# A change to a kernel

A Trainium2 kernel in Tile. Each change is traced through the code before it is run; then its result is given, and at the end why.

## The inputs

From the reference program:

~~~python
D_MODEL = 1024
BATCH = 1
SEQ = 256
DEPTH = 1
CHUNK = 64
MIX_WIDTH = D_MODEL
CONV_A_WIDTH = D_MODEL // 4
CONV_A_K = 3
CONV_B_WIDTH = D_MODEL // 4
CONV_B_K = 31
SB_HEAD_DIM = 64
SB_HEADS = (MIX_WIDTH - CONV_A_WIDTH - CONV_B_WIDTH) // SB_HEAD_DIM
SB_WIDTH = SB_HEADS * SB_HEAD_DIM
SB_BLOCK = 128
D_FF = 4 * D_MODEL
IN_COLS = 3 * CONV_A_WIDTH + 2 * CONV_B_WIDTH + 3 * SB_WIDTH
RMS_EPS = 1e-6
LN_EPS = 1e-5
DEPTH_2 = 2
N_A_LAYERS = DEPTH_2 // 2
N_B_LAYERS = DEPTH_2 - N_A_LAYERS
RET_HEADS = 4
RET_QK_DIM = D_MODEL // RET_HEADS
RET_V_DIM = 2 * RET_QK_DIM
RET_CHUNK = 128
DIFF_HEAD_DIM = 64
DIFF_HEADS = D_MODEL // (2 * DIFF_HEAD_DIM)
Q_BLOCK = 128
D_FF_2 = ((8 * D_MODEL // 3 + 127) // 128) * 128
CONV_WIDTH = 3
ROPE_BASE = 10000.0
EPS = 1e-6
_drawn_inputs = setup_inputs
def setup_inputs(seed=0):
    out = dict(first_inputs(seed))
    for name, value in second_inputs(seed + 1).items():
        if name != "x":
            out[name + "_2"] = value
    return out
def setup_inputs(seed=0):
    import zlib
    import numpy as np
    out = dict(_drawn_inputs(seed))
    spreads = {}
    factors = {'ln_b_b': 3.476,
     'a_norm_post_2': 2.74,
     'kv_norm_2': 3.876,
     'b_norm_pre_2': 5.746,
     'b_norm_post_2': 16.257,
     'b_subln_2': 14.965,
     'ffn_norm_post_2': 3.316}
    for name, (base, spread) in spreads.items():
        noise = np.random.default_rng([zlib.crc32(name.encode()), seed]).standard_normal(out[name].shape)
        drawn = base * np.exp(spread * noise) if base else spread * noise
        out[name] = __import__('jax').numpy.asarray(drawn.astype(out[name].dtype))
    for name, factor in factors.items():
        out[name] = (out[name] * factor).astype(out[name].dtype)
    return out
~~~

## The kernel

This version passes the check below. Parts that the changes do not touch are left out, as marked.

~~~python
import heapq
import math
from contextlib import ExitStack
import concourse.bass as bass
import concourse.tile as tile
from concourse import mybir
from concourse._compat import with_exitstack
from concourse.masks import make_identity
F32 = mybir.dt.float32
F32R = mybir.dt.float32r
BF16 = mybir.dt.bfloat16
AF = mybir.ActivationFunctionType
ALU = mybir.AluOpType
AX = mybir.AxisListType
PSUM = bass.MemoryType.PSUM
P = 128
S = 256
D = 1024
KD = D // P
EPS = 1e-6
LN_EPS = 1e-5
FF = 4 * D
FF2 = 2816
NF = FF // P
NF2 = FF2 // P
RH = 4
DH = 8
LAG = 5
TAIL = 7
RING = 8
RAWS = 3
KEEP = 5
WARM = 32
HALVED = 6
HELD_CHUNKS = 2
URGENT = 8
BIGS = 5
LAM_INIT = 0.8 - 0.6 * math.exp(-0.3)
GAINS = ["g_ffn", "g_final", "a_norm_pre_2", "a_norm_post_2", "ffn_norm_pre_2:0",
# ... lines 40 to 45 left out
GA0 = SUB0 + 1
NCH = GA0 + KD
SBW = 384
COS0, SIN0, DEC0, ONE0, TRI0 = 0, 256, 512, 2048, 2048 + 2 * SBW
NCONST = TRI0 + 2 * P
V_AFTER = 1
MIX_KT = [4, 5, 6, 7, 0, 2, 3, 1]
def lagged(n, first):
    d = 0
    for i in range(first, n + LAG):
        if i < n:
            yield "up", i
        while d <= i - LAG:
            yield "down", d
            d += 1
def plan():
    u = []
    def ws(w, c):
        u.append(("ws", w, c))
    def xs(w, c):
        for j in range(4):
            u.append(("xs", w, c, j))
    def kt(w, i):
        u.append(("kt", w, i))
# ... lines 70 to 116 left out
    def __init__(self):
        self.fired = False
        self.waiters = []
class Op:
    def __init__(self, flow, prio, cost, lag, calls):
        self.prio, self.cost, self.lag, self.calls = prio, cost, lag, calls
        self.end = Ev()
        self.done = Ev()
class Flow:
    def __init__(self):
        self.now = 0.0
        self.seq = 0
        self.heap = []
        self.free = {}
        self.queue = {}
    def at(self, t, kind, fn):
        self.seq += 1
        heapq.heappush(self.heap, (t, kind, self.seq, fn))
    def fire(self, ev):
        ev.fired = True
        for w in ev.waiters:
            self.at(self.now, 0, w)
        ev.waiters = []
    def spawn(self, gen):
        done = Ev()
        def step():
            while True:
                try:
                    ev = next(gen)
                except StopIteration:
                    self.fire(done)
                    return
                if isinstance(ev, Op):
                    ev = ev.done
                if not ev.fired:
                    ev.waiters.append(step)
                    return
        self.at(self.now, 0, step)
        return done
    def op(self, engine, prio, cost, calls, lag=160.0):
        o = Op(self, prio, cost, lag, calls)
        self.seq += 1
        heapq.heappush(self.queue.setdefault(engine, []), (prio, self.seq, o))
        self.at(max(self.now, self.free.get(engine, 0.0)), 1, lambda: self.kick(engine))
        return o
    def kick(self, engine):
        q = self.queue[engine]
        if not q or self.free.get(engine, 0.0) > self.now:
            return
        _, _, o = heapq.heappop(q)
        for fn, a, k in o.calls:
            fn(*a, **k)
        end = self.now + o.cost
        self.free[engine] = end
        self.at(end, 0, lambda: self.fire(o.end))
        self.at(end + o.lag, 0, lambda: self.fire(o.done))
        self.at(end, 1, lambda: self.kick(engine))
    def run(self):
        while self.heap:
            self.now, _, _, fn = heapq.heappop(self.heap)
            fn()
class Slots:
    def __init__(self, flow, n, make):
        self.flow, self.left, self.make = flow, n, make
        self.waiting = []
    def get(self, n=1):
        if self.waiting or self.left < n:
            ev = Ev()
            self.waiting.append((n, ev))
            yield ev
        else:
            self.left -= n
        got = [self.make() for _ in range(n)]
        return got[0] if n == 1 else got
    def put(self, n=1):
        self.left += n
        while self.waiting and self.waiting[0][0] <= self.left:
            k, ev = self.waiting.pop(0)
            self.left -= k
            self.flow.fire(ev)
CHAIN, ATT, EVAC, SPLIT, IDLE, MAIN = range(6)
class Acts:
    def __init__(self, both):
        self.both = both
        self.hi, self.lo = both[:, 0], both[:, 1]
        self.reset()
    def reset(self):
        self.ready = [[Ev(), Ev()], [Ev(), Ev()]]
        self.hi_in = [[Ev(), Ev()], [Ev(), Ev()]]
def size(ap):
    n = 1
    for s in ap.shape[1:]:
        n *= s
    return n
@with_exitstack
def chain_kernel(ctx: ExitStack, tc: tile.TileContext, x_in, wpack, gains, chan, small_rows, consts, out):
    nc = tc.nc
    flow = Flow()
    units = plan()
    counter = [0]
    def nm(base):
        counter[0] += 1
        return f"{base}_{counter[0]}"
    cpool = ctx.enter_context(tc.tile_pool(name="cpool", bufs=1))
    rawp = ctx.enter_context(tc.tile_pool(name="rawp", bufs=RAWS))
    ringp = ctx.enter_context(tc.tile_pool(name="ringp", bufs=RING))
    bigp = ctx.enter_context(tc.tile_pool(name="bigp", bufs=BIGS))
    tinyp = ctx.enter_context(tc.tile_pool(name="tinyp", bufs=24))
    bankp = ctx.enter_context(tc.tile_pool(name="bankp", bufs=8, space=PSUM))
    def slots(pool, n, shape, dt, tag):
        def make():
            return pool.tile(shape, dt, tag=tag, name=nm(tag), bufs=n)
        return Slots(flow, n, make)
    banks = slots(bankp, 8, [P, 512], F32, "bank")
    big = slots(bigp, BIGS, [P, D], F32, "big")
    raw = slots(rawp, RAWS, [P, 2 * D], F32, "raw")
    def make_unit():
        hi = ringp.tile([P, D], F32R, tag="hi", name=nm("hi"))
        lo = ringp.tile([P, D], F32R, tag="lo", name=nm("lo"))
        return hi, lo
    ring = Slots(flow, RING, make_unit)
    def tiny(n):
        return tinyp.tile([P, 4], F32, tag="tiny", name=nm("tiny"))[:, :n]
    def tt(p, out, a, b, op):
        return flow.op("dve", p, size(out) / 0.96 + 68, [(nc.vector.tensor_tensor, (out, a, b), {"op": op})])
    def stt(p, out, a, s, b, op0, op1):
        return flow.op("dve", p, size(out) / 0.96 + 129,
                       [(nc.vector.scalar_tensor_tensor, (out, a, s, b), {"op0": op0, "op1": op1})])
    def ts(p, out, a, s1, s2, op0, op1=None):
        kw = {"op0": op0}
        cost = size(out) / (0.96 if a.space == PSUM else 1.92) + 68 + 61 * sum(not isinstance(v, (float, type(None))) for v in (s1, s2))
        if op1 is not None:
            kw["op1"] = op1
        return flow.op("dve", p, cost, [(nc.vector.tensor_scalar, (out, a, s1, s2), kw)])
    def act(p, out, a, func, **kw):
        extra = 51 if a.space == PSUM else 94
        extra += 93 * sum(k in kw and not isinstance(kw[k], float) for k in ("scale", "bias", "accum_out"))
        return flow.op("act", p, size(out) / 1.2 + extra, [(nc.scalar.activation, (out, a, func), kw)])
    def pool(p, cost, fn, *a, **kw):
        return flow.op("pool", p, cost, [(fn, a, kw)])
    def load(dst, src, nbytes, more=0.0):
        return flow.op("dma", 0, nbytes / 340.0 + 60 + more, [(nc.sync.dma_start, (dst, src), {})], lag=2000.0)
    def mm(dst, lhsT, rhs, start, stop):
        return (nc.tensor.matmul, (dst,), {"lhsT": lhsT, "rhs": rhs, "start": start, "stop": stop})
    def pe(p, cost, calls):
        return flow.op("pe", p, cost, calls, lag=210.0)
    def tp(p, pairs):
        return pe(p, 96 * len(pairs) + 90, [(nc.tensor.transpose, (dst, src, ident), {}) for dst, src in pairs])
    def split_to(p, hi, lo, src):
        yield act(p, hi, src, AF.Copy)
        yield tt(p, lo, src, hi.bitcast(F32), ALU.subtract)
    def halves(ap):
        return [ap[:, 0:512], ap[:, 512:1024]]
    x_t = [cpool.tile([P, D], F32, tag=f"x{t}", name=f"x{t}") for t in range(2)]
    def load_x(t):
        return [load(x_t[t][:, c:c + 512], x_in[t * P:(t + 1) * P, c:c + 512], P * 512 * 4) for c in (0, 512)]
    x_ready = [load_x(0), None]
    def load_gain(i):
        g = yield from big.get()
        o = load(g, gains[i].partition_broadcast(P), P * D * 4)
        return g, o
    raw_at = {}
    unit_at = {}
    unit_hi = [Ev() for _ in units]
    unit_done = [Ev() for _ in units]
    state = {"pos": 0, "hold": None, "fine": False, "begun": False}
    def load_half(t, pair, c, more=0.0):
        cs = slice(c * D, (c + 1) * D)
        return load(t[:, cs], wpack[pair][:, cs], P * D * 4, more)
    def loader():
        for pair in range(1, len(units) // 2):
            t = yield from raw.get()
            if pair < HALVED:
                ops = [load_half(t, pair, c) for c in range(2)]
            else:
                ops = [load(t, wpack[pair], P * 2 * D * 4)] * 2
            raw_at[pair] = (t, ops, [2])
            flow.fire(pair_seen[pair])
            yield ops[1].end
    pair_seen = [Ev() for _ in range(len(units) // 2)]
    def split_one(i, src, left):
        hi, lo = unit_at[i]
        while state["hold"] is not None and i >= state["pos"] + KEEP:
            yield state["hold"]
        n = HELD_CHUNKS if state["hold"] is not None or state["fine"] else 1
        w = D // n
        for c in range(n):
            o = act(SPLIT, hi[:, c * w:c * w + w], src[:, c * w:c * w + w], AF.Copy)
        yield o
        flow.fire(unit_hi[i])
        for c in range(n):
            cs = slice(c * w, c * w + w)
            o = tt(SPLIT, lo[:, cs], src[:, cs], hi[:, cs].bitcast(F32), ALU.subtract)
        yield o
        left[0] -= 1
        if not left[0]:
            raw.put()
        flow.fire(unit_done[i])
    def splitter():
        for i in range(len(units)):
            unit_at[i] = yield from ring.get()
            yield pair_seen[i // 2]
            t, ops, left = raw_at[i // 2]
            yield ops[i % 2]
            flow.spawn(split_one(i, t[:, (i % 2) * D:(i % 2 + 1) * D], left))
    def take(kind, w):
        i = state["pos"]
        state["pos"] = i + 1
        assert units[i][0] == kind and units[i][1] == w, (i, units[i], kind, w)
        yield unit_hi[i]
        return unit_at.pop(i) + (unit_done[i],)
    def release(slot, op, n=1):
        def body():
            yield op
            slot.put(n)
        flow.spawn(body())
    ident = cpool.tile([P, P], F32, tag="ident", name="ident")
    make_identity(nc, ident)
    mhalf = cpool.tile([P, 4], F32, tag="mhalf", name="mhalf")
    nc.gpsimd.memset(mhalf, -0.5)
    ch = cpool.tile([P, GA0], F32, tag="ch", name="ch")
    sx = Acts(cpool.tile([P, 2, KD, S], F32R, tag="xhl", name="xhl"))
    junk = cpool.tile([P, 512], BF16, tag="junk", name="junk")
    warm = cpool.tile([P, 512], F32R, tag="warm", name="warm")
    nc.gpsimd.memset(warm.bitcast(F32), 0.0)
    def warm_up():
        b = yield from banks.get()
        for _ in range(WARM):
            if state["begun"]:
                break
            o = pe(IDLE, 1180 if flow.now == 0.0 else 430 if flow.now < 6100.0 else 230, [mm(b, warm[:, 0:P], warm, True, True)])
            yield o.end
        yield o
        banks.put()
    def rstd_of(p, v, width=1):
        r = tiny(width)
        yield pool(p, 470, nc.gpsimd.tensor_tensor, r, v, mhalf[:, :width], op=ALU.pow)
        return r
    def square(p, ss, i, src):
        return act(p, junk, src, AF.Square, scale=1.0 / 32.0, accum_out=ss[:, i:i + 1])
    def rstd_halves(p, srcs, ready):
        ss = tiny(2)
        ops = []
        for i in range(2):
            yield ready[i]
            ops.append(square(p, ss, i, srcs[i]))
        for o in ops:
            yield o
        v = tiny(1)
        yield ts(p, v, ss[:, 0:1], ss[:, 1:2], EPS, ALU.add, ALU.add)
        return (yield from rstd_of(p, v))
    def to_channels(p, t, half, xs, dst):
        pt = yield from banks.get()
        yield tp(p, [(pt[:, j * P:(j + 1) * P], xs[:, half * 512 + j * P:half * 512 + (j + 1) * P]) for j in range(4)])
        ksl = slice(half * 4, half * 4 + 4)
        tsl = slice(t * P, (t + 1) * P)
        p3 = pt.rearrange("p (k c) -> p k c", k=4)
        yield act(p, dst.hi[:, ksl, tsl], p3, AF.Copy)
        flow.fire(dst.hi_in[t][half])
        yield tt(p, dst.lo[:, ksl, tsl], p3, dst.hi[:, ksl, tsl].bitcast(F32), ALU.subtract)
        banks.put()
        flow.fire(dst.ready[t][half])
    def prenorm(t, xs, dests, ready):
        p = CHAIN + 0.1 * t
        r = yield from rstd_halves(p, halves(x_t[t]), ready)
        waits = []
        for n, ((g, gop), dst) in enumerate(dests):
            if not isinstance(g, list):
                g = halves(g)
            yield gop
            if n:
                for w in waits:
                    yield w
                waits = []
            for half in range(2):
                cs = slice(half * 512, half * 512 + 512)
                yield stt(p, xs[:, cs], x_t[t][:, cs], r, g[half], ALU.mult, ALU.mult)
                waits.append(flow.spawn(to_channels(p, t, half, xs, dst)))
            p = EVAC + 0.1 * t
        for w in waits:
            yield w
    def residual_add(t, acc, ready):
        ops = []
        for x, a, o in zip(halves(x_t[t]), acc, ready):
            yield o
            ops.append(tt(CHAIN + 0.1 * t, x, x, a, ALU.add))
        release(banks, ops[1], 2)
        return ops
    def residual_post(t, acc, ready, g, hg):
        p = CHAIN + 0.1 * t
        g, gop = g
        yield gop
        ss = tiny(2)
        xs, hs, gs = halves(x_t[t]), halves(hg), halves(g)
        yield ready[0]
        s0 = square(p, ss, 0, acc[0])
        def times_gain():
            yield s0
            yield tt(p, hs[0], acc[0], gs[0], ALU.mult)
# ... lines 416 to 429 left out
    def join(p, out, d):
        yield act(p, out, d[:, S:], AF.Copy)
        yield tt(p, out, d[:, :S], out, ALU.add)
    def wstat(dst, w, sx):
        hi, lo, whole = yield from take("ws", w)
# ... lines 435 to 438 left out
        for half in range(2):
# ... lines 440 to 442 left out
            if merged:
                for two in (ks[:2], ks[2:]):
                    o = pe(MAIN, 458, [mm(dst.rearrange("p (a c) -> p a c", a=2), h3[:, k, :], sx.both[:, :, k, :], k == 0, False) for k in two])
                    yield o.end
                for two in (ks[:2], ks[2:]):
                    o = pe(MAIN, 240, [mm(dst[:, S:], l3[:, k, :], sx.hi[:, k, :], False, k == KD - 1) for k in two])
                    yield o.end
            else:
                for k in ks:
                    o = pe(MAIN, 360, [
                        mm(dst, h3[:, k, :], sx.hi[:, k, :], k == 0, False),
                        mm(dst, h3[:, k, :], sx.lo[:, k, :], False, False),
                        mm(dst, l3[:, k, :], sx.hi[:, k, :], False, k == KD - 1)])
                    yield o.end
        release(ring, o)
        return o
    def xstat_mm(dst, u, j, t, sx):
        hi, lo, whole = u
        tsl = slice(t * P, (t + 1) * P)
        ks = [(2 * j + kk, slice(kk * 512, kk * 512 + 512)) for kk in range(2)]
        parts = (sx.hi_in[t][j // 2], sx.hi, hi), (whole, sx.hi, lo), (sx.ready[t][j // 2], sx.lo, hi)
        for n, (ev, a, b) in enumerate(parts):
            yield ev
            state["begun"] = True
            o = pe(MAIN, 454, [mm(dst, a[:, k, tsl], b[:, cs], n == 0 and k == 0, n == 2 and k == KD - 1) for k, cs in ks])
            yield o.end
        return o
    def xstat_tokens(w, sx, evacs):
        us = []
        for t in range(2):
            for c, evac in enumerate(evacs):
                d = yield from banks.get()
                for j in range(4):
                    if t == 0:
                        us.append((yield from take("xs", w)))
                    o = yield from xstat_mm(d, us[4 * c + j], j, t, sx)
                    if t == 1:
                        release(ring, o)
                flow.spawn(evac(t, d, o))
    def xstat(w, sx, evac):
        dst = yield from banks.get(2)
        ops = [None, None]
        for j in range(4):
            u = yield from take("xs", w)
            for t in range(2):
                ops[t] = yield from xstat_mm(dst[t], u, j, t, sx)
            release(ring, ops[1])
        for t in range(2):
            flow.spawn(evac(t, dst[t], ops[t]))
    def down_mm(acc, n, i, t, u, y, parts=(0, 1)):
        (hi, lo, whole), (yh, yl) = u, y
        yield whole
        tsl = slice(t * P, (t + 1) * P)
        first, last = i == 0, i == n - 1
# ... lines 497 to 504 left out
    class Down:
        def __init__(self, w, n, chain, sx, tail=TAIL):
            self.w, self.n, self.i, self.chain, self.sx = w, n, 0, chain, sx
            self.late_done = Ev()
            self.tail = tail
            self.late = []
            self.acc = None
# ... lines 512 to 540 left out
        def by_parts(self):
            ready = [Ev(), Ev()]
            flow.spawn(self.chain(1, self.acc[1], ready))
            for part in range(2):
                for i, u, y, free in self.late:
                    o = yield from down_mm(self.acc, self.n, i, 1, u, y, (part,))
                flow.spawn(self.tell(o[0], ready[part]))
            flow.fire(self.late_done)
        def tell(self, o, ev):
            yield o
            flow.fire(ev)
        def held(self, o, ev):
            yield o[0]
            state["hold"] = ev
            if self.sx is None:
                yield self.late_done
            else:
                for e in self.sx.ready[0]:
                    yield e
            state["hold"] = None
            flow.fire(ev)
        def then(self, ev, chain):
            yield ev
            yield from chain
        def let(self, o, free):
            release(ring, o[1])
            if free is not None:
                release(free, o[1])
    def simple_evac(fn):
        return fn
    def mix_phase(mp):
        t = yield from raw.get()
        ops = [load_half(t, 0, 0, 1700.0)]
        gch = mp.tile([P, KD], F32, tag="gch", name="gch")
        gop = load(gch, chan[:, GA0:GA0 + KD], P * KD * 4)
        ops.append(load_half(t, 0, 1))
        x_ready[1] = load_x(1)
        raw_at[0] = (t, ops, [2])
        flow.fire(pair_seen[0])
        flow.spawn(warm_up())
        flow.spawn(loader())
        flow.spawn(splitter())
        def first_half(p, t, half, xs):
            pt = yield from banks.get()
            yield tp(p, [(pt[:, j * P:(j + 1) * P], xs[:, half * 512 + j * P:half * 512 + (j + 1) * P]) for j in range(4)])
            yield gop
            ksl = slice(half * 4, half * 4 + 4)
            tsl = slice(t * P, (t + 1) * P)
            p3 = pt.rearrange("p (k c) -> p k c", k=4)
            g3 = gch[:, ksl].rearrange("p (k c) -> p k c", c=1)
            yield tt(SPLIT + 0.5 if half > t else p, p3, p3, g3.broadcast_to([P, 4, P]), ALU.mult)
            yield act(p, sx.hi[:, ksl, tsl], p3, AF.Copy)
            flow.fire(sx.hi_in[t][half])
            yield tt(SPLIT + 0.5 if half > t else p, sx.lo[:, ksl, tsl], p3, sx.hi[:, ksl, tsl].bitcast(F32), ALU.subtract)
            banks.put()
            flow.fire(sx.ready[t][half])
        def first(t, xs):
            p = CHAIN + 0.1 * t
            r = yield from rstd_halves(p, halves(x_t[t]), x_ready[t])
            waits = []
            for half in range(2):
                cs = slice(half * 512, half * 512 + 512)
                yield ts(p, xs[:, cs], x_t[t][:, cs], r, None, ALU.mult)
                waits.append(flow.spawn(first_half(p, t, half, xs)))
            for w in waits:
                yield w
            big.put()
        for t in range(2):
            xs = yield from big.get()
            flow.spawn(first(t, xs))
        one = mp.tile([P, 2 * SBW], F32, tag="one", name="one")
        tri = mp.tile([P, P], F32, tag="tri", name="stri")
        def late_loads():
            yield raw_seen2
            cop = load(ch, chan[:, 0:GA0], P * GA0 * 4)
            oop = load(one, consts[:, ONE0:ONE0 + 2 * SBW], P * 2 * SBW * 4)
            top = load(tri, consts[:, TRI0 + P:TRI0 + 2 * P], P * P * 4)
            yield cop
            yield oop
            yield top
            act(EVAC, identb, ident, AF.Copy)
            yield act(EVAC, trib, tri, AF.Copy)
        raw_seen2 = pair_seen[3]
        consts_in = flow.spawn(late_loads())
        betas = [mp.tile([P, 2, SBW], F32, tag=f"beta{n}", name=f"beta{n}") for n in range(2)]
        free_betas = list(betas)
        gam = mp.tile([P, 2, SBW], F32, tag="gam", name="gam")
        run = mp.tile([P, 2, SBW], F32, tag="run", name="run")
# ... lines 629 to 631 left out
        trib = mp.tile([P, P], BF16, tag="trib", name="trib")
        identb = mp.tile([P, P], BF16, tag="identb", name="identb")
        vp = mp.tile([P, 2, 4, 192], F32, tag="vp", name="vp")
        nc.gpsimd.memset(vp.rearrange("p t i (j c) -> p t i j c", j=3)[:, :, :, 1, :], 0.0)
        v_ready = [Ev(), Ev()]
        def v_evac(t, d, o):
            yield o
            src = d.rearrange("p (i j c) -> p i j c", i=4, j=2)
            yield act(EVAC, vp[:, t].rearrange("p i (j c) -> p i j c", j=3)[:, :, 0:3:2, :], src, AF.Copy)
            banks.put()
            flow.fire(v_ready[t])
        yh = mp.tile([P, KD, S], F32R, tag="yh", name="yh")
        yl = mp.tile([P, KD, S], F32R, tag="yl", name="yl")
        y_ready = [Ev() for _ in range(KD)]
        gpad = mp.tile([P, 2, S + 30], F32, tag="gpad", name="gpad")
        nc.gpsimd.memset(gpad[:, :, 0:30], 0.0)
        sgs = slots(mp, 2, [P, S], F32, "sg")
        glus = [Ev(), Ev()]
        def glu(t, d, o):
            yield o
            sg = yield from sgs.get()
            yield act(EVAC, sg, d[:, S:], AF.Sigmoid)
            yield tt(EVAC, sg, d[:, :S], sg, ALU.mult)
            banks.put()
            pt = yield from banks.get()
            yield tp(EVAC, [(pt[:, c * P:(c + 1) * P], sg[:, c * P:(c + 1) * P]) for c in range(2)])
            sgs.put()
            yield act(EVAC, gpad[:, :, 30 + t * P:30 + (t + 1) * P], pt[:, :S].rearrange("p (c s) -> p c s", c=2), AF.Copy)
            banks.put()
            flow.fire(glus[t])
        yield from xstat_tokens("w_in", sx, [glu])
        cb = mp.tile([P, 2, S], F32, tag="cb", name="cb")
        xn = gpad[:, :, 0:S]
        def conv_b():
            for g in glus:
                yield g
            yield consts_in
            o = None
            for j in range(31):
                for c in range(2):
                    if o is not None:
                        yield o.end
                    w = ch[:, CB0 + 31 * c + j:CB0 + 31 * c + j + 1]
                    if j == 0:
                        o = ts(IDLE, cb[:, c, :], gpad[:, c, j:j + S], w, ch[:, BB0 + c:BB0 + c + 1], ALU.mult, ALU.add)
                    else:
                        o = stt(IDLE, cb[:, c, :], gpad[:, c, j:j + S], w, cb[:, c, :], ALU.mult, ALU.add)
            yield o
            subs = []
            def norm(t):
                pt = yield from banks.get()
                yield tp(ATT, [(pt[:, c * P:(c + 1) * P], cb[:, c, t * P:(t + 1) * P]) for c in range(2)])
                st6 = mp.tile([P, 6], F32, tag=f"st6{t}", name=nm("st6"))
                yield flow.op("dve", ATT, 340, [(nc.vector.bn_stats, (), {"out": st6, "in_": pt[:, :S]})])
                mv = mp.tile([P, 2], F32, tag=f"mv{t}", name=nm("mv"))
                yield flow.op("dve", ATT, 80, [(nc.vector.bn_aggr, (), {"out": mv, "in_": st6})])
                v = tiny(1)
                yield ts(ATT, v, mv[:, 1:2], LN_EPS, None, ALU.add)
                r = yield from rstd_of(ATT, v)
                yield ts(ATT, xn[:, t, :], pt[:, :S], mv[:, 0:1], r, ALU.subtract, ALU.mult)
                banks.put()
            def swish(c):
                pt = yield from banks.get()
                yield tp(ATT, [(pt[:, t * P:(t + 1) * P], xn[:, t, c * P:(c + 1) * P]) for t in range(2)])
                sg = yield from sgs.get()
                g, b = ch[:, LG0 + c:LG0 + c + 1], ch[:, LB0 + c:LB0 + c + 1]
                o = act(ATT, sg, pt[:, :S], AF.Sigmoid, scale=g, bias=b)
                z = cb[:, c, :]
                yield ts(ATT, z, pt[:, :S], g, b, ALU.mult, ALU.add)
                yield o
                banks.put()
                yield tt(ATT, z, z, sg, ALU.mult)
                sgs.put()
                yield from split_to(ATT, yh[:, 2 + c, :], yl[:, 2 + c, :], z)
                flow.fire(y_ready[2 + c])
            for f in [flow.spawn(norm(t)) for t in range(2)]:
                yield f
            for c in range(2):
                subs.append(flow.spawn(swish(c)))
# ... lines 711 to 713 left out
        def sb_av(i, j, at, yp, beta, v_ok):
            cs = slice(j * 64, j * 64 + P)
            yield tp(ATT, [(at[:, b * P:(b + 1) * P], beta[:, j, c0:c0 + P]) for b, c0 in enumerate((0, P, 2 * P))])
            ah = yield from ahs.get()
            yield act(ATT, ah, at[:, 0:384], AF.Copy)
            yield v_ready[0]
            yield v_ready[1]
            if j == 1:
                yield v_ok
            yield pe(ATT, 650, [mm(yp[:, 0:S], vp[:, 0, i, cs], ah[:, 0:S], j == 0, False),
                                mm(yp[:, P:S], vp[:, 1, i, cs], ah[:, S:384], False, j == 1)])
            ahs.put()
        def stick(i, pr):
# ... lines 727 to 757 left out
            bgr.put()
            yield tt(ATT, bf[:, 0:2 * SBW - 1], bf[:, 0:2 * SBW - 1], rf[:, 1:2 * SBW], ALU.mult)
            brun.put()
            at0, at1, yp = yield from banks.get(3)
# ... lines 762 to 764 left out
            yield av1
            free_betas.append(beta)
            bbeta.put()
            yield from split_to(ATT, yh[:, 4 + i, :], yl[:, 4 + i, :], yp[:, :S])
            banks.put(3)
            flow.fire(y_ready[4 + i])
        def qk_evac(pp, o, dst):
            yield o
            yield act(EVAC, dst, pp[:, :S], AF.Copy)
            banks.put()
        for i in range(4):
            pr = []
            for what in range(2):
                pp = yield from banks.get()
                o = yield from wstat(pp[:, :S], "w_in", sx)
                d = yield from qks.get()
                pr.append((d, flow.spawn(qk_evac(pp, o, d))))
            flow.spawn(stick(i, pr))
            if i == V_AFTER:
                yield from xstat("w_in", sx, v_evac)
        def conv_a(c, banks3, o1, o2, o3):
            pc, ph, pb = banks3
            yield o1
            ac = mp.tile([P, S], F32, tag=f"ac{c}", name=nm("ac"))
            yield act(EVAC, ac, pc[:, :S], AF.Copy)
            banks.put()
            up = mp.tile([P, S + 2], F32, tag=f"up{c}", name=nm("up"))
            nc.gpsimd.memset(up[:, 0:2], 0.0)
            yield o2
            yield tt(EVAC, up[:, 2:], ph[:, :S], ac, ALU.mult)
            banks.put()
            yield consts_in
            ca = ac
            yield ts(EVAC, ca, up[:, 2:], ch[:, CA0 + 3 * c + 2:CA0 + 3 * c + 3], None, ALU.mult)
            for j in (1, 0):
                yield stt(EVAC, ca, up[:, j:j + S], ch[:, CA0 + 3 * c + j:CA0 + 3 * c + j + 1], ca, ALU.mult, ALU.add)
            yield o3
            yield tt(EVAC, ca, pb[:, :S], ca, ALU.mult)
            banks.put()
            yield from split_to(EVAC, yh[:, c, :], yl[:, c, :], ca)
            flow.fire(y_ready[c])
        for c in range(2):
            trio, ops = [], []
            evs = [Ev() for _ in range(3)]
            pc = yield from banks.get()
            o1 = yield from wstat(pc[:, :S], "w_in", sx)
            ph = yield from banks.get()
            o2 = yield from wstat(ph[:, :S], "w_in", sx)
            pb = yield from banks.get()
            o3 = yield from wstat(pb[:, :S], "w_in", sx)
            flow.spawn(conv_a(c, (pc, ph, pb), o1, o2, o3))
        g_ffn = yield from load_gain(G_FFN)
        def chain(t, acc, o):
            xs = yield from big.get()
            ops = yield from residual_add(t, acc, o)
            yield from prenorm(t, xs, [(g_ffn, sx)], ops)
            big.put(2 if t == 1 else 1)
# ... lines 822 to 824 left out
    def chain_post(t, acc, o, g_post, dests):
        xs = yield from big.get()
        ops = yield from residual_post(t, acc, o, g_post, xs)
        yield from prenorm(t, xs, dests, ops)
        big.put(1 + (1 + len(dests) if t == 1 else 0))
    def ff_phase(fp):
# ... lines 831 to 836 left out
        f8 = [fp.tile([P, 8, S], F32R, tag=f"f8{c}", name=f"f8{c}") for c in "hl"]
        nat = fp.tile([P, 2, D], F32, tag="nat", name="nat")
# ... lines 839 to 842 left out
            def nat_evac(t, d, o):
                yield o
                n = nat[:, t, cs]
                yield act(EVAC, n, d, AF.Relu)
                banks.put()
                yield tt(EVAC, n, n, n, ALU.mult)
                pt = yield from banks.get()
                yield tp(EVAC, [(pt[:, j * P:(j + 1) * P], n[:, j * P:(j + 1) * P]) for j in range(4)])
                tsl = slice(t * P, (t + 1) * P)
                yield from split_to(EVAC, f8[0][:, ks, tsl], f8[1][:, ks, tsl], pt.rearrange("p (k c) -> p k c", k=4))
                banks.put()
                flow.fire(r8[c][t])
# ... lines 855 to 858 left out
        def evac(pp, o, y):
            yield o
            rl = yield from rls.get()
            yield from join(EVAC, rl, pp)
            banks.put()
            yield stt(EVAC, rl, rl, 0.0, rl, ALU.max, ALU.mult)
            yield from split_to(EVAC, y[0], y[1], rl)
            rls.put()
# ... lines 867 to 869 left out
        def chain(t, acc, o):
            xs = yield from big.get()
            ops = yield from residual_add(t, acc, o)
            r = yield from rstd_halves(CHAIN + 0.1 * t, halves(x_t[t]), ops)
            g, gop = g_final
            yield gop
            ops = [stt(CHAIN + 0.1 * t, xh_, xh_, r, g_, ALU.mult, ALU.mult) for xh_, g_ in zip(halves(x_t[t]), halves(g))]
            yield from prenorm(t, xs, [(a_pre, sx)], ops)
            big.put(3 if t == 1 else 1)
# ... lines 879 to 887 left out
    def preload(func):
        return act(IDLE, junk[:, 0:1], mhalf[:, 0:1], func)
    def both_of(evs):
        for e in evs:
            yield e
    def ret_phase(rp):
        cosb = rp.tile([P, 1, S], F32, tag="cos", name="cosb")
        sinb = rp.tile([P, 1, S], F32, tag="sin", name="sinb")
# ... lines 896 to 898 left out
        oh = rp.tile([P, 16, S], F32R, tag="oh", name="oh")
        ol = rp.tile([P, 16, S], F32R, tag="ol", name="ol")
        o_ready = [[Ev(), Ev()] for _ in range(RH)]
        vs = Slots(flow, 1, lambda: [rp.tile([P, 2, 512], F32R, tag=f"v{c}", name=nm("v")) for c in "hl"])
        qs = [Slots(flow, 1, lambda w=w: rp.tile([P, 2, S], F32, tag=f"q{w}", name=nm("q"))) for w in range(2)]
        rots = Slots(flow, 1, lambda: [rp.tile([P, 2, S], F32, tag=f"rot{c}", name=nm("rot")) for c in "csq"])
        pds = Slots(flow, 1, lambda: [rp.tile([P, 384], d, tag=f"pd{c}", name=nm("pd")) for c, d in (("f", F32), ("h", F32R), ("l", F32R))])
# ... lines 906 to 923 left out
        def scores(h, q, k, qr, kr, out_ev, dec, dop):
# ... lines 925 to 942 left out
            out_ev.append(pd)
        def values(h, t, pd, v, sg, sg_done, other):
            pdh, pdl = pd[1], pd[2]
            od = yield from banks.get()
# ... lines 947 to 972 left out
        def tail(h, pd_ev, pd_box, v, v_in, sg_box, sg_ev):
            yield pd_ev
            for e in v_in:
                yield e
            for t in range(2):
                yield sg_ev[t]
                flow.spawn(values(h, t, pd_box[0], v, sg_box[t], sg_ev[t], None))
# ... lines 980 to 987 left out
            def v_evac(t, d, o, v=v, v_in=v_in):
                yield o
                yield from split_to(EVAC, v[0][:, t, :], v[1][:, t, :], d)
                banks.put()
                flow.fire(v_in[t])
# ... lines 993 to 995 left out
            def g_evac(t, d, o, sg_box=sg_box, sg_ev=sg_ev):
                yield o
                sg_box[t] = yield from sgs.get()
                yield act(EVAC, sg_box[t], d, AF.Silu)
                banks.put()
                flow.fire(sg_ev[t])
# ... lines 1002 to 1021 left out
    def conv_phase(layer, fp, gain_ids, chain_of):
# ... lines 1023 to 1026 left out
        cvs = Slots(flow, 3, lambda: [fp.tile([P, S], F32, tag=f"cv{c}", name=nm("cv"), bufs=3) for c in range(2)])
        sums = Slots(flow, 2, lambda: [fp.tile([P, S], F32, tag=f"sum{c}", name=nm("sum"), bufs=2) for c in range(2)])
        nat = fp.tile([P, 2, D], F32, tag="nat", name="nat")
        n_ready = [[Ev(), Ev()], [Ev(), Ev()]]
        def conv(p, ps, cv, gu, i):
            c0 = FC0 + (layer * 44 + gu * NF2 + i) * 4
            yield act(p, cv, ps, AF.Identity, scale=ch[:, c0 + 2:c0 + 3], bias=ch[:, c0 + 3:c0 + 4])
            for j in (1, 0):
                sh = 2 - j
                yield stt(p, cv[:, sh:], ps[:, 0:S - sh], ch[:, c0 + j:c0 + j + 1], cv[:, sh:], ALU.mult, ALU.add)
# ... lines 1037 to 1067 left out
        def nat_evac_of(c):
            def nat_evac(t, d, o):
                yield o
                yield act(EVAC, nat[:, t, c * 512:(c + 1) * 512], d, AF.Copy)
                banks.put()
                flow.fire(n_ready[c][t])
            return nat_evac
# ... lines 1075 to 1080 left out
        def early(i, y):
            pp = yield from banks.get()
            yield from gate(pp, None, None, i, y, i)
# ... lines 1084 to 1095 left out
    def diff_phase(dp, sb):
        rowt = dp.tile([P, 256], F32, tag="rowt", name="rowt")
        tri = dp.tile([P, 1, P], F32, tag="tri", name="tri")
        r_op = load(rowt, small_rows.partition_broadcast(P), P * 256 * 4)
        t_op = load(tri[:, 0, :], consts[:, TRI0:TRI0 + P], P * P * 4)
        nlam = dp.tile([P, 1], F32, tag="nlam", name="nlam")
        subg = dp.tile([P, 1], F32, tag="subg", name="subg")
        def lam():
            yield r_op
            lv = rowt[:, 0:256].rearrange("p (a b c) -> p a b c", a=2, b=2)
            lprod = dp.tile([P, 2, 64], F32, tag="lprod", name="lprod")
            yield tt(EVAC, lprod, lv[:, :, 0, :], lv[:, :, 1, :], ALU.mult)
            lsum = dp.tile([P, 2], F32, tag="lsum", name="lsum")
            yield flow.op("dve", EVAC, 200, [(nc.vector.tensor_reduce, (lsum, lprod), {"axis": AX.X, "op": ALU.add})])
            lexp = dp.tile([P, 2], F32, tag="lexp", name="lexp")
            yield act(EVAC, lexp, lsum, AF.Exp)
            yield stt(EVAC, nlam, lexp[:, 1:2], LAM_INIT, lexp[:, 0:1], ALU.subtract, ALU.subtract)
            yield ts(EVAC, subg, ch[:, SUB0:SUB0 + 1], 1.0 - LAM_INIT, None, ALU.mult)
        yh = dp.tile([P, KD, S], F32R, tag="yh", name="dyh")
        yl = dp.tile([P, KD, S], F32R, tag="yl", name="dyl")
        qks = [Slots(flow, 2, lambda w=w: dp.tile([P, S], F32, tag=f"q{w}", name=nm("q"), bufs=2))
# ... lines 1117 to 1120 left out
        def evac(pp, o, d, p, merged):
            yield o
            if merged:
                yield from join(p, d, pp)
            else:
                yield act(p, d, pp[:, :S], AF.Copy)
            banks.put()
# ... lines 1128 to 1212 left out
        v = dp.tile([P, 2, D], F32, tag="v", name="dv")
        v_in = [Ev() for _ in range(4)]
        def v_evac_of(c):
            def v_evac(t, d, o):
                yield o
                yield act(EVAC, v[:, t, c * 512:c * 512 + 512], d, AF.Copy)
                banks.put()
                flow.fire(v_in[2 * c + t])
            return v_evac
# ... lines 1222 to 1235 left out
        def coarse():
            yield heads[-1]
            state["fine"] = False
# ... lines 1239 to 1243 left out
    def last_chain(t, acc, o, g):
        hg = yield from big.get()
        ops = yield from residual_post(t, acc, o, g, hg)
        for half in range(2):
            yield ops[half]
            cs = slice(half * 512, half * 512 + 512)
            load(out[t * P:(t + 1) * P, cs], x_t[t][:, cs], P * 512 * 4)
        big.put()
    def main():
        with tc.tile_pool(name="mixp", bufs=1, reuse_waits="tile") as mp:
            yield from mix_phase(mp)
        with tc.tile_pool(name="ffp", bufs=1, reuse_waits="tile") as fp:
            yield from ff_phase(fp)
        with tc.tile_pool(name="retp", bufs=1, reuse_waits="tile") as rp:
            yield from ret_phase(rp)
        with tc.tile_pool(name="bresp", bufs=1, reuse_waits="tile") as bp:
            sb = Acts(bp.tile([P, 2, KD, S], F32R, tag="bhl", name="bhl"))
            with tc.tile_pool(name="cf0p", bufs=1, reuse_waits="tile") as fp:
                yield from conv_phase(0, fp, (F0_POST, KV_G, B_PRE), lambda f_post, kv_g, b_pre: (
                    lambda t, acc, o: chain_post(t, acc, o, f_post, [(kv_g, sx), (b_pre, sb)])))
            with tc.tile_pool(name="difp", bufs=1, reuse_waits="tile") as dp:
                yield from diff_phase(dp, sb)
        with tc.tile_pool(name="cf1p", bufs=1, reuse_waits="tile") as fp:
            yield from conv_phase(1, fp, (F1_POST,), lambda g: (lambda t, acc, o: last_chain(t, acc, o, g)))
    flow.spawn(main())
    with tc.manual_schedule():
        flow.run()
    assert state["pos"] == len(units), (state, units[state["pos"] - 1], len(units), flow.now, banks.left, banks.waiting, big.left, ring.left, raw.left)
def _weight(inputs, name):
    import numpy as np
    base, _, idx = name.partition(":")
    a = np.asarray(inputs[base])
    return a[int(idx or 0)] if a.ndim == 3 else a
# ... lines 1277 to 1293 left out
    def put(at, a, per):
        a = np.asarray(a).reshape(per, -1, P)
        n = a.shape[1]
        c[:, at:at + n * per] = a.transpose(2, 1, 0).reshape(P, n * per)
# ... lines 1298 to 1320 left out
        diag = np.where(i >= j, np.exp(lg * np.maximum(i - j, 0.0)), 0.0) / 16.0
# ... lines 1322 to 1330 left out
def kernel(**inputs):
# ... lines 1332 to 1347 left out
    args = [nc.dram_tensor(n, a.shape, F32, kind="ExternalInput").ap() for n, a in arrays.items()]
    res = nc.dram_tensor("out_0_dram", (S, D), F32, kind="ExternalOutput").ap()
# ... lines 1350 to 1354 left out
~~~

## The check

Each version is built for the chip and then run in the instruction-level simulator with its race detector on. The run must end, and the outputs must be finite and agree with the reference within bounds. A version can fail by a data race, a semaphore race, a deadlock, NaN or inf, wrong values, a read of memory that it has not written, or a refusal by the build. The simulator fills memory that was never written with NaN and refuses most reads of bytes that still belong to an earlier tile. Tile gives a tile its slot at its first write; tiles of one tag take their slots in the order in which the code first writes them, while other ready work may be reordered; a deadlock over slots is found when the kernel is built. The race detector takes semaphore waits and drains, with what follows from them, as order. Queue order serves between TensorE's matmuls and transposes, except in the row-tile case below; on another engine it does not order a compute instruction's write after an earlier compute instruction's read, whatever the distance. It also counts as data races, when nothing orders them, two engines on one PSUM bank and 32-partition quadrant, reads included; two matmuls from different row tiles of one tiling mode into one bank and quadrant; and two Pool instructions in which different Q7 cores both read or both write the same 16 partitions, the cores being counted from each operand's start partition. A wait on an engine's compute instruction covers its earlier compute instructions. Most reads of SBUF or PSUM bytes last written under another tensor's name are refused, padding included.

## Change 1, to the kernel above

~~~diff
--- before.py
+++ after.py
@@ -270,7 +270,17 @@
     x_t = [cpool.tile([P, D], F32, tag=f"x{t}", name=f"x{t}") for t in range(2)]
     def load_x(t):
         return [load(x_t[t][:, c:c + 512], x_in[t * P:(t + 1) * P, c:c + 512], P * 512 * 4) for c in (0, 512)]
-    x_ready = [load_x(0), None]
+    def side_load(dst, src, nbytes):
+        return flow.op("dma2", 0, nbytes / 340.0 + 400, [(nc.scalar.dma_start, (dst, src), {})], lag=2000.0)
+    def load_first_x():
+        src = x_in[0:P, :]
+        a = load(x_t[0][:, 0:512], src[:, 0:512], P * 512 * 4)
+        g = side_load(gch, chan[:, GA0:GA0 + KD], P * KD * 4)
+        b = side_load(x_t[0][:, 512:], src[:, 512:], P * 512 * 4)
+        return [a, b], g
+    gch = cpool.tile([P, KD], F32, tag="gch", name="gch")
+    x_first, gop = load_first_x()
+    x_ready = [x_first, None]
     def load_gain(i):
         g = yield from big.get()
         o = load(g, gains[i].partition_broadcast(P), P * D * 4)
@@ -312,13 +322,29 @@
         if not left[0]:
             raw.put()
         flow.fire(unit_done[i])
+    def split_first(src, left, ops):
+        hi, lo = unit_at[0]
+        cols = [slice(0, 512), slice(512, D)]
+        for cs, landed in zip(cols, ops):
+            yield landed
+            yield act(CHAIN, hi[:, cs], src[:, cs], AF.Copy)
+        flow.fire(unit_hi[0])
+        for cs in cols:
+            o = tt(SPLIT, lo[:, cs], src[:, cs], hi[:, cs].bitcast(F32), ALU.subtract)
+        yield o
+        left[0] -= 1
+        flow.fire(unit_done[0])
     def splitter():
         for i in range(len(units)):
             unit_at[i] = yield from ring.get()
             yield pair_seen[i // 2]
             t, ops, left = raw_at[i // 2]
+            src = t[:, (i % 2) * D:(i % 2 + 1) * D]
+            if i == 0:
+                flow.spawn(split_first(src, left, ops[0]))
+                continue
             yield ops[i % 2]
-            flow.spawn(split_one(i, t[:, (i % 2) * D:(i % 2 + 1) * D], left))
+            flow.spawn(split_one(i, src, left))
     def take(kind, w):
         i = state["pos"]
         state["pos"] = i + 1
@@ -456,18 +482,20 @@
                     yield o.end
         release(ring, o)
         return o
-    def xstat_mm(dst, u, j, t, sx):
+    def xstat_mm(dst, u, j, t, sx, low_last=False):
         hi, lo, whole = u
         tsl = slice(t * P, (t + 1) * P)
         ks = [(2 * j + kk, slice(kk * 512, kk * 512 + 512)) for kk in range(2)]
         parts = (sx.hi_in[t][j // 2], sx.hi, hi), (whole, sx.hi, lo), (sx.ready[t][j // 2], sx.lo, hi)
+        if low_last:
+            parts = parts[0], parts[2], parts[1]
         for n, (ev, a, b) in enumerate(parts):
             yield ev
             state["begun"] = True
             o = pe(MAIN, 454, [mm(dst, a[:, k, tsl], b[:, cs], n == 0 and k == 0, n == 2 and k == KD - 1) for k, cs in ks])
             yield o.end
         return o
-    def xstat_tokens(w, sx, evacs):
+    def xstat_tokens(w, sx, evacs, low_last=False):
         us = []
         for t in range(2):
             for c, evac in enumerate(evacs):
@@ -475,7 +503,7 @@
                 for j in range(4):
                     if t == 0:
                         us.append((yield from take("xs", w)))
-                    o = yield from xstat_mm(d, us[4 * c + j], j, t, sx)
+                    o = yield from xstat_mm(d, us[4 * c + j], j, t, sx, low_last)
                     if t == 1:
                         release(ring, o)
                 flow.spawn(evac(t, d, o))
@@ -570,9 +598,7 @@
         return fn
     def mix_phase(mp):
         t = yield from raw.get()
-        ops = [load_half(t, 0, 0, 1700.0)]
-        gch = mp.tile([P, KD], F32, tag="gch", name="gch")
-        gop = load(gch, chan[:, GA0:GA0 + KD], P * KD * 4)
+        ops = [[load(t[:, c:c + 512], wpack[0][:, c:c + 512], P * 512 * 4, 850.0) for c in (0, 512)]]
         ops.append(load_half(t, 0, 1))
         x_ready[1] = load_x(1)
         raw_at[0] = (t, ops, [2])
@@ -594,20 +620,42 @@
             yield tt(SPLIT + 0.5 if half > t else p, sx.lo[:, ksl, tsl], p3, sx.hi[:, ksl, tsl].bitcast(F32), ALU.subtract)
             banks.put()
             flow.fire(sx.ready[t][half])
-        def first(t, xs):
-            p = CHAIN + 0.1 * t
-            r = yield from rstd_halves(p, halves(x_t[t]), x_ready[t])
-            waits = []
+        r_t = mp.tile([P, 2], F32, tag="rt", name="rt")
+        r_in = [Ev(), Ev()]
+        ones = mp.tile([P, P], F32, tag="ones", name="ones")
+        nc.gpsimd.memset(ones, 1.0)
+        diag = mp.tile([P, S], F32, tag="diag", name="diag")
+        r_row = mp.tile([P, S], F32, tag="rrow", name="rrow")
+        r_sq = mp.tile([P, S], F32, tag="rsq", name="rsq")
+        def factor(t):
+            p = EVAC + 0.1 * t
+            ss = tiny(2)
+            ops = []
+            for i, xs in enumerate(halves(x_t[t])):
+                yield x_ready[t][i]
+                ops.append(square(p, ss, i, xs))
+            for o in ops:
+                yield o
+            v = tiny(1)
+            yield ts(p, v, ss[:, 0:1], ss[:, 1:2], EPS, ALU.add, ALU.add)
+            yield pool(p, 470, nc.gpsimd.tensor_tensor, r_t[:, t:t + 1], v, mhalf[:, :1], op=ALU.pow)
+            flow.fire(r_in[t])
+            yield ts(p, diag[:, t * P:(t + 1) * P], ident, r_t[:, t:t + 1], None, ALU.mult)
+        def factors():
+            for f in [flow.spawn(factor(t)) for t in range(2)]:
+                yield f
+            pt = yield from banks.get()
+            yield pe(EVAC, 560, [mm(pt[:, :S], ones, diag, True, True)])
+            yield act(EVAC, r_row, pt[:, :S], AF.Copy)
+            yield act(EVAC, r_sq, pt[:, :S], AF.Square)
+            banks.put()
+        def first(t):
             for half in range(2):
-                cs = slice(half * 512, half * 512 + 512)
-                yield ts(p, xs[:, cs], x_t[t][:, cs], r, None, ALU.mult)
-                waits.append(flow.spawn(first_half(p, t, half, xs)))
-            for w in waits:
-                yield w
-            big.put()
+                yield x_ready[t][half]
+                flow.spawn(first_half(CHAIN + 0.1 * t, t, half, x_t[t]))
         for t in range(2):
-            xs = yield from big.get()
-            flow.spawn(first(t, xs))
+            flow.spawn(first(t))
+        factors_in = flow.spawn(factors())
         one = mp.tile([P, 2 * SBW], F32, tag="one", name="one")
         tri = mp.tile([P, P], F32, tag="tri", name="stri")
         def late_loads():
@@ -637,7 +685,8 @@
         def v_evac(t, d, o):
             yield o
             src = d.rearrange("p (i j c) -> p i j c", i=4, j=2)
-            yield act(EVAC, vp[:, t].rearrange("p i (j c) -> p i j c", j=3)[:, :, 0:3:2, :], src, AF.Copy)
+            yield r_in[t]
+            yield act(EVAC, vp[:, t].rearrange("p i (j c) -> p i j c", j=3)[:, :, 0:3:2, :], src, AF.Identity, scale=r_t[:, t:t + 1])
             banks.put()
             flow.fire(v_ready[t])
         yh = mp.tile([P, KD, S], F32R, tag="yh", name="yh")
@@ -650,8 +699,9 @@
         def glu(t, d, o):
             yield o
             sg = yield from sgs.get()
-            yield act(EVAC, sg, d[:, S:], AF.Sigmoid)
-            yield tt(EVAC, sg, d[:, :S], sg, ALU.mult)
+            yield r_in[t]
+            yield act(EVAC, sg, d[:, S:], AF.Sigmoid, scale=r_t[:, t:t + 1])
+            yield stt(EVAC, sg, d[:, :S], r_t[:, t:t + 1], sg, ALU.mult, ALU.mult)
             banks.put()
             pt = yield from banks.get()
             yield tp(EVAC, [(pt[:, c * P:(c + 1) * P], sg[:, c * P:(c + 1) * P]) for c in range(2)])
@@ -659,7 +709,7 @@
             yield act(EVAC, gpad[:, :, 30 + t * P:30 + (t + 1) * P], pt[:, :S].rearrange("p (c s) -> p c s", c=2), AF.Copy)
             banks.put()
             flow.fire(glus[t])
-        yield from xstat_tokens("w_in", sx, [glu])
+        yield from xstat_tokens("w_in", sx, [glu], True)
         cb = mp.tile([P, 2, S], F32, tag="cb", name="cb")
         xn = gpad[:, :, 0:S]
         def conv_b():
@@ -770,7 +820,8 @@
             flow.fire(y_ready[4 + i])
         def qk_evac(pp, o, dst):
             yield o
-            yield act(EVAC, dst, pp[:, :S], AF.Copy)
+            yield factors_in
+            yield tt(EVAC, dst, pp[:, :S], r_row, ALU.mult)
             banks.put()
         for i in range(4):
             pr = []
@@ -786,7 +837,7 @@
             pc, ph, pb = banks3
             yield o1
             ac = mp.tile([P, S], F32, tag=f"ac{c}", name=nm("ac"))
-            yield act(EVAC, ac, pc[:, :S], AF.Copy)
+            yield tt(EVAC, ac, pc[:, :S], r_sq, ALU.mult)
             banks.put()
             up = mp.tile([P, S + 2], F32, tag=f"up{c}", name=nm("up"))
             nc.gpsimd.memset(up[:, 0:2], 0.0)
@@ -798,6 +849,7 @@
             yield ts(EVAC, ca, up[:, 2:], ch[:, CA0 + 3 * c + 2:CA0 + 3 * c + 3], None, ALU.mult)
             for j in (1, 0):
                 yield stt(EVAC, ca, up[:, j:j + S], ch[:, CA0 + 3 * c + j:CA0 + 3 * c + j + 1], ca, ALU.mult, ALU.add)
+            yield tt(EVAC, ca, ca, r_row, ALU.mult)
             yield o3
             yield tt(EVAC, ca, pb[:, :S], ca, ALU.mult)
             banks.put()
~~~

### Trace

**Step 1. Inventory.**
- Loads: `x_t[0]` columns 512: and `gch` go through `nc.scalar.dma_start` on a new flow queue "dma2". `gch` moves from `mp` to `cpool` (32 bytes per partition), and `gop` becomes an outer name.
- `split_first`: unit 0 gets its own splitter over two 512-column loads; it touches `hi`, `lo`, `left`, `unit_hi[0]`, `unit_done[0]`.
- `xstat_mm`/`xstat_tokens`: `low_last` reorders the three partial products.
- `mix_phase`: unit 0's load becomes two, kept as a list in `ops[0]`.
- `first` loses normalisation, `xs` and its `big` slot. New tiles are `r_t`, `ones`, `diag`, `r_row`, `r_sq`, with generators `factor` and `factors` and one PSUM bank.
- Evacuations `v_evac`, `glu`, `qk_evac`, `conv_a` apply the row factor afterwards.

**Step 2. First loads.** Does anything use `gch` or `gop` before it exists? `gch = cpool.tile(...)` precedes `x_first, gop = load_first_x()`. The old assignment in `mix_phase` is gone, so `yield gop` in `first_half` resolves to the outer Op. `g` writes all eight `gch` columns, and `yield gop` precedes the multiply. `x_t[0]` is fully written: columns 0:512 by `a`, 512:1024 by `b`. `x_ready[0]` is a list of two Ops, which `spawn` handles through `ev = ev.done`. The Trainium skill's DMA page lists plain DMAs from ACT as hardware-generated, so the queue is legal. Real completion waits come from tile tracking, not from the flow's modelled lag. Closed.

**Step 3. Unit 0 splitting.** `ops` is `[[A, B], C]`; at i=0 `ops[0]` is the list, at i=1 `ops[1]` is the Op of the second half. `raw_at[0]` is set before `splitter` is spawned. Columns 0:512 and 512:1024 cover `hi` and `lo`.

`left` starts at 2, and `split_first` decrements without `raw.put()`. Can the slot leak? Unit 0's low subtracts are queued at SPLIT after its second ACT. Unit 1's data comes after another load of about 1542+60 ns, while the ACT copy needs about 520 ns, so its subtracts queue later at the same priority. Unit 0 takes `left` to 1; unit 1 takes it to 0 and puts. Even in reverse order, two of three raw slots would remain and `loader` would continue. `take` pops `unit_at[0]` only after `yield unit_hi[0]`, and `split_first` has bound `hi, lo` by then. Not a hang.

**Step 4. Product order.** With `low_last`, the order is hi·hi, lo·hi, hi·lo. At j=0, n=0, k=0 `start` is true, for the only time. At j=1, n=1, k=2,3 both flags are false. At j=3, n=2, k=7 `stop` is true. Each event travels with its tuple: `sx.ready[t][j // 2]` with `sx.lo`, `whole` with `lo`. The final part waits on `whole`, so the last `o` follows every read of the unit. Three products are still summed.

**Step 5. Unnormalised activations.** `first_half` transposes `x_t[t]`, shape [128, 1024], slices `half*512+j*128`; both bounds fit. It awaits the matching half's load. Each transpose and `g3` multiply gives x·g by channel, without r. Every consumer of `w_in` must therefore supply r once per factor. The residual in `x_t` is only read here; later `residual_add` writes are ordered by tile tracking.

**Step 6. The row factor.** `square` scales by 1/32, hence a mean over 1024; `ts` adds both halves and EPS; Pool's pow with -0.5 writes `r_t[:, t:t+1]`. `r_in[t]` fires after that yield. `diag[:, 0:128]` and `[:, 128:256]` each get `ident * r`, so all 256 columns are written. `ones.T @ diag` puts at [m, n] the sum over k, which is r of token n, on all partitions. `ones` is memset when `mix_phase` runs, before the matmul is emitted. The output is 256 fp32, 1024 bytes, inside a 2 KiB bank, both flags true. `r_row` and `r_sq` are ACT reads of that bank, both before `banks.put()`. Pool operands are SBUF only and all start at partition 0.

**Step 7. Algebra of the consumers.**
- `glu`: sigmoid(r·b), then (a·r)·sigmoid; tokens lie on partitions, so the column `r_t[:, t:t+1]` is right.
- `v_evac`: Identity with the same pointer scale; `vp` is token-major too.
- q and k: `pp[:, :S] * r_row`, channels on partitions and tokens along the free axis.
- `conv_a`: `ac = pc·r²`, `up = ph·ac`, which equals the product of two normalised terms before the shifts. After the three taps, `ca * r_row` supplies r at the output token for `pb`. Multiplying `pb` before the shifts would have been a different matter; it is not done.

Each VectorE instruction has at most one PSUM tensor input, as the Trainium skill's PSUM page requires; its pointer scalars do not count.

**Step 8. Is `r_sq` written before `conv_a` reads it?** `conv_a` has no `yield factors_in` before its first read. Before `pc = yield from banks.get()`, the loop obtained eight `pp` banks of eight. So at least one `pp` was put back, and `qk_evac` does that only after `yield factors_in` and its multiply. `factors` writes both `r_row` and `r_sq` before its event fires. Closed by the bank count.

**Step 9. Can `factors` starve for its bank?** A circle would need all eight banks held by waiting q/k while `factors` queues. `Slots` is first-come. The loads before `x_t[1]` total roughly 0.8+3.4+1.6 µs, x itself 1.7 µs plus 2 µs lag, so the factor is requested near 10–13 µs. The glu product alone is 24 PE operations of 454 ns, about 11 µs, starting only after the first weights arrive, and each q/k needs further weight loads. Few q/k banks exist at that request. `first_half`, `warm_up` and `glu` return banks without needing `factors`; `glu` needs only `r_in`.

**Step 10. Space and removed pieces.** `mp` grows by 512+3·1024 bytes plus the small `r_t`, about 3.6 KiB. Its total cannot be formed, since part of `mix_phase`'s allocations (`stick` and neighbours) is left out; the visible tags do not collide. The removed `xs` and its `big.put()` go together, so the slot count balances. Removing `for w in waits` only removed the wait for that put; consumers await `hi_in` and `ready`.

**Step 11. Weighing.** No fault survives. The riskiest new access is `conv_a`'s read of `r_sq` without its own wait; the eight `pp` banks before `pc` close it. Residual risk lies in the unprinted SBUF total and the bank timing of step 9. The forecast is a pass.

Verdict before the run: it passes the check (chance of passing: 88 in 100).

### Result

The version passed the check.

## Why change 1 passed

A near version read memory that it had not written, or went out of bounds:

~~~text
RuntimeError: Attempt to read data for sbuf tensor hi_5_117 (id: 34) accessed memory that's uninitialized
~~~

From that version to this one:

~~~diff
--- before.py
+++ after.py
@@ -134,6 +134,4 @@
         heapq.heappush(self.heap, (t, kind, self.seq, fn))
     def fire(self, ev):
-        if ev.fired:
-            return
         ev.fired = True
         for w in ev.waiters:
@@ -331,5 +329,5 @@
             yield landed
             yield act(CHAIN, hi[:, cs], src[:, cs], AF.Copy)
-            flow.fire(unit_hi[0])
+        flow.fire(unit_hi[0])
         for cs in cols:
             o = tt(SPLIT, lo[:, cs], src[:, cs], hi[:, cs].bitcast(F32), ALU.subtract)
~~~

The easiest place to break is the moment `unit_hi[0]` fires. `take` returns unit 0 as soon as that event fires, and the first `pe` call in `xstat_mm` issues two matmuls together: k=0 reads `hi` columns 0:512 and k=1 reads 512:1024. Both column ranges must have been written by copies already issued.

`split_first` keeps this right because `flow.fire(unit_hi[0])` stands after the `for cs, landed` loop, behind both passes over the line `yield act(CHAIN, hi[:, cs], ...)`.

The near version fired it inside the loop. The consumer was released after the first copy, so the k=1 matmul could be issued before the second copy, which waits on its own load. Tile orders a read only after writes already issued, so nothing ordered that matmul after the copy. The message names `hi_5_117` as uninitialized. Counting the `nm` calls (`raw` 1, the glu `bank` 2, the `warm_up` `bank` 3, the loader's `raw` 4), `hi_5` is unit 0's tile. That it was the k=1 matmul of j=0 is likely; the message does not name the reader.

The deciding rule, from the code and the message: an event that releases a reader must follow the issue of every write to the bytes read.

The trace in hindsight. The pass was reached, but without the near version's risk being asked about. Step 3 comes nearest: "Columns 0:512 and 512:1024 cover `hi` and `lo`" and `take` pops only after `yield unit_hi[0]`. It never tests where the fire stands relative to the loop. Step 11 names "`conv_a`'s read of `r_sq`" as riskiest, which step 8 closes by the bank count.

Step 10's "about 3.6 KiB" is false: 512 + 3072 + 8 = 3592 bytes, 3.5 KiB.

Steps 9 and 10 rested on estimated timing and an unformed space total; the result settles both for the build and simulator. A chip run is not run.

To carry over. When one load and copy is cut into pieces that share one ready event, check that the event fires only after the last piece read by any instruction it releases has been issued, not after the first piece.
